# A change to a kernel

A Trainium2 kernel in Tile. Each change is traced through the code before it is run; then its result is given, and at the end why.

## The inputs

From the reference program:

~~~python
D_MODEL = 2048
BATCH = 1
SEQ = 256
DEPTH = 2
N_MIXERS = 2
N_CONV_LAYERS = (DEPTH + 1) // 2
N_DN_LAYERS = DEPTH // 2
CONV_KERNEL = 31
DN_HEAD_K = 128
DN_HEAD_V = 128
DN_NUM_K_HEADS = D_MODEL // DN_HEAD_K
DN_NUM_V_HEADS = 2 * DN_NUM_K_HEADS
DN_KEY_DIM = DN_NUM_K_HEADS * DN_HEAD_K
DN_VALUE_DIM = DN_NUM_V_HEADS * DN_HEAD_V
DN_QKV_DIM = 2 * DN_KEY_DIM + DN_VALUE_DIM
DN_IN_DIM = DN_QKV_DIM + DN_VALUE_DIM + 4 * DN_NUM_V_HEADS
DN_SHORT_CONV = 5
CHUNK = 64
FFN_HIDDEN = ((8 * D_MODEL // 3 + 255) // 256) * 256
RMS_EPS = 1e-6
LN_EPS = 1e-5
kernel_name = "hybrid_conformer_gdn_encoder"
~~~

The reference program's inputs, by name, type and shape:

~~~text
x: float32 [1, 256, 2048]
mix_norm: float32 [2, 2048]
ffn_norm: float32 [2, 2048]
final_norm: float32 [2048]
cv_w_pw1: float32 [1, 2048, 4096]
cv_b_pw1: float32 [1, 4096]
cv_w_dw: float32 [1, 31, 2048]
cv_b_dw: float32 [1, 2048]
cv_ln_g: float32 [1, 2048]
cv_ln_b: float32 [1, 2048]
cv_w_pw2: float32 [1, 2048, 2048]
cv_b_pw2: float32 [1, 2048]
dn_w_in: float32 [1, 2048, 12416]
dn_w_conv: float32 [1, 5, 8192]
dn_a_log: float32 [1, 2, 32]
dn_dt_bias: float32 [1, 2, 32]
dn_norm_w: float32 [1, 128]
dn_w_out: float32 [1, 4096, 2048]
ffn_w_gate_up: float32 [2, 2048, 11264]
ffn_w_down: float32 [2, 5632, 2048]
~~~

## The kernel

This version passes the check below. Parts that the changes do not touch are left out, as marked.

~~~python
from contextlib import ExitStack, nullcontext
import concourse.bass as bass
import concourse.tile as tile
from concourse import mybir
from concourse._compat import with_exitstack
F32 = mybir.dt.float32
F32R = mybir.dt.float32r
AF = mybir.ActivationFunctionType
ALU = mybir.AluOpType
AX = mybir.AxisListType
P = 128
S = 256
D = 2048
KD = D // P
FFN = 5632
KF = FFN // P
NKH = 16
NVH = 32
TAPS = 31
CK = 8
CS = 4
NEG = -1.0e30
PSB = {"lin": 3, "sum": 1, "a": 1, "b": 2, "g": 1}
HP = 550
OUT0 = 26
LAST = 2500
ORDER = "q0 zzz q1 zzzzzzzz q2 v0 q3 zzz v1 q4 v2 q5 zzz v3 q6 v4 q7 zzz v5 v6 zzzz v7 zzzzzzzz".split()
LAG = 6
STEP = 3
CHAIN = 1200
FIRST = 4
SHIFTED = 6
NPE = [5] * 12 + [6, 6, 6, 13]
NPOOL = [11] * 12 + [11, 11, 11, 4]
NDIAG = 16
WP = 800
RAW = 3
HI = 4
XB = 6
FIRSTS = 4
PRE = 4
MORE = 2
PAR = {}
_n = 0
for _name, _w in (
    ("mixn", 2 * KD), ("ffnn", 2 * KD), ("finn", KD), ("bpw1", 2 * KD),
    ("bdw", KD), ("lng", KD), ("lnb", KD), ("bpw2", KD), ("wcv", 64 * 5), ("nw", 1),
    ("alog", 1), ("dtb", 1), ("wdw", KD * TAPS),
):
    PAR[_name] = _n
    _n += _w
NPAR = _n
CST = {}
NRES = PAR["wdw"]
_n = 0
for _name, _w in (
    ("ident", P), ("ones", P), ("le", P), ("ge", P), ("lt", P), ("gt", P), ("maskf", P), ("maskb", P),
    ("sel", 16), ("bmask", 4), ("fm", 1), ("bm", 1), ("sgn", 1), ("mhalf", 1),
    ("eps6", 1), ("eps5", 1),
# ... lines 60 to 62 left out
NCST = _n
def fv(ap, off, *dims):
    return bass.AP(ap.tensor, ap.offset + off, [list(ap.ap[0]), *[list(d) for d in dims]])
class Trunk:
    def __init__(self, ctx, tc, x, par, cst, pw1, pw2, win, wout, gu, dn, out):
# ... lines 68 to 70 left out
        nc = self.nc
        pool = lambda name, **kw: ctx.enter_context(tc.tile_pool(name=name, bufs=1, **kw))
        self.cp = pool("const")
        self.wp = pool("weights")
        self.sp = pool("small")
        self.xp = pool("acts")
        self.ps = pool("psum", space=bass.MemoryType.PSUM)
        self.uid = 0
        self.pending = None
        self.tasks = None
        self.ahead = self.more = None
        self.split_ahead = []
        self.turn = False
        self.parts, self.nsplit = None, 0
        self.cst = self.cp.tile([P, NCST], F32, name="cst_sb")
        self.par = self.cp.tile([P, NRES], F32, name="par_sb")
        self.dram = pool("scratch", space=bass.MemoryType.DRAM)
        self.h_d = self.dram.tile([P, KD, S], F32, name="h_d")
    def new_h(self):
        self.hs = ExitStack()
        hp = self.hs.enter_context(self.tc.tile_pool(name=self.nm("resid"), bufs=1))
        self.h = [hp.tile([P, S], F32, tag=f"h{k}", name=self.nm(f"h{k}")) for k in range(KD)]
    def load_h(self, src, a=0, b=KD):
        for k in range(a, b):
            self.nc.sync.dma_start(self.h[k], src[:, k, :])
    def load_first(self, srcs):
        nc = self.nc
        raws = [self.raw_tile() for _ in range(2 * len(srcs))]
        part = lambda c, a, b: [
            nc.sync.dma_start(raws[c // CK * len(srcs) + i][:, (a + c % CK) * P : (b + c % CK) * P],
                              s[:, (c + a) * P : (c + b) * P]) for i, s in enumerate(srcs)]
        self.load_h(self.x, 0, 1)
        nc.scalar.dma_start(self.par, self.par_d[:, :NRES])
        part(0, 0, CS)
        self.load_h(self.x, 1, CS)
        part(CS, 0, CS)
        self.load_h(self.x, CS, CK)
        part(CK, 0, CK)
        self.load_h(self.x, CK, KD)
        nc.sync.dma_start(self.cst, self.cst_d)
        self.ahead = [raws[: len(srcs)], raws[len(srcs) :]]
    def free_h(self):
        self.hs.close()
    def nm(self, base):
        self.uid += 1
        return f"{base}_{self.uid}"
    def c(self, name, i=0, n=None):
        w = n if n is not None else 1
        return self.cst[:, CST[name] + i : CST[name] + i + w]
    def mat(self, name):
        return self.cst[:, CST[name] : CST[name] + P]
    def p(self, name, i=0):
        return self.par[:, PAR[name] + i : PAR[name] + i + 1]
    def raw_tile(self):
        self.turn = not self.turn
        pool = self.more if self.more is not None and self.turn else self.wp
        return pool.tile([P, CK * P], F32, tag="raw", bufs=RAW, name=self.nm("raw"))
    def raw_weights(self, src, k0, n):
        raw = self.raw_tile()
        self.raw_dma = self.nc.sync.dma_start(raw[:, : n * P], src[:, k0 * P : (k0 + n) * P])
        return raw
    def halves(self, raw, i, n, pool=None):
        nc = self.nc
        r = raw[:, i * P : (i + n) * P]
        self.nsplit += 1
        bufs = XB if pool else HI
        if self.parts is not None and self.nsplit % 3 == 0:
            pool, bufs = self.parts, MORE
        hi, lo = ((pool or self.wp).tile([P, CS * P], F32R, tag=t, bufs=bufs, name=self.nm(t))[:, : n * P] for t in ("hi", "lo"))
        with self.tc.high_priority(WP):
            nc.scalar.copy(hi, r)
            nc.vector.tensor_tensor(lo, r, hi.bitcast(F32), op=ALU.subtract)
        return [(hi[:, x * P : (x + 1) * P], lo[:, x * P : (x + 1) * P]) for x in range(n)]
    def products(self, srcs, kt, acts, wide=False, tags=("lin",), pool=None, order=None):
        nc = self.nc
        order = order or range(kt)
        accs = [self.ps.tile([P, 512], F32, tag=t, bufs=PSB[t], name=self.nm("acc")) for t in tags]
        for k0 in range(0, kt, CK):
            n = min(CK, kt - k0)
            raws = self.ahead.pop(0) if self.ahead else [self.raw_weights(s, k0, n) for s in srcs]
            for i in range(0, n, CS):
                m = min(CS, n - i)
                ws = [self.split_ahead.pop(0) if self.split_ahead else self.halves(r, i, m, pool) for r in raws]
                for x in range(k0 + i, k0 + i + m):
                    k = order[x]
                    a = acts[k]
                    first, last = x == 0, x == kt - 1
                    for acc, w in zip(accs, ws):
                        hi, lo = w[k - k0 - i]
                        if wide:
                            if not first:
                                nc.tensor.matmul(acc[:, S:], lo, a[:, :S], start=False, stop=False)
                            nc.tensor.matmul(acc, hi, a, start=first, stop=last)
                            if first:
                                nc.tensor.matmul(acc[:, S:], lo, a[:, :S], start=False, stop=False)
                        else:
                            nc.tensor.matmul(acc[:, :S], hi, a[:, :S], start=first, stop=False)
                            nc.tensor.matmul(acc[:, :S], hi, a[:, S:], start=False, stop=False)
                            nc.tensor.matmul(acc[:, :S], lo, a[:, :S], start=False, stop=last)
                if self.tasks is not None:
                    self.step()
        if self.pending is not None:
            with self.tc.high_priority(HP):
                self.rstd = self.pending()
            self.pending = None
        return [(acc[:, :S], acc[:, S:]) if wide else acc[:, :S] for acc in accs]
    def spawn(self, task):
        self.tasks.append([self.now, task])
    def step(self):
        self.now += 1
        for t in list(self.tasks):
            if t[0] <= self.now:
                with self.tc.high_priority(CHAIN):
                    n = next(t[1], None)
                if n is None:
                    self.tasks.remove(t)
                else:
                    t[0] = self.now + n
    def linear(self, src, kt, acts, wide=False):
        return self.products([src], kt, acts, wide)[0]
    def split(self, dst, src, eng=None):
        nc = self.nc
        nc.scalar.copy(dst[:, :S], src)
        (eng or nc.vector).tensor_tensor(dst[:, S:], src, dst[:, :S].bitcast(F32), op=ALU.subtract)
    def norm_begin(self):
        self.ss = self.sp.tile([P, S], F32, tag="ss", bufs=2, name=self.nm("ss"))
        self.ss_n = 0
        self.xs = [None] * KD
    def norm_tile(self, k, wname, wi, prep=True, first=None):
# ... lines 200 to 202 left out
        if prep:
            xs = self.xp.tile([P, 2 * S], F32R, tag=f"xs{k}", name=self.nm(f"xs{k}"))
# ... lines 205 to 212 left out
        if self.ss_n:
            sq = (first or self.sp).tile([P, S], F32, tag="m" if first else "sq", bufs=4 if first else 1, name=self.nm("sq"))
        last = not prep and k == KD - 1
# ... lines 216 to 218 left out
        else:
            (nc.vector if last else nc.gpsimd).tensor_tensor(sq, h, h, op=ALU.mult)
        self.rest = sq if last else None
        if last:
            self.warm(AF.Sqrt, self.ss)
        elif self.ss_n:
            (nc.vector if first else nc.gpsimd).tensor_tensor(self.ss, self.ss, sq, op=ALU.add)
        self.ss_n += 1
    def token_sum(self, *ts):
        acc = self.ps.tile([P, S], F32, tag="sum", bufs=PSB["sum"], name=self.nm("tsum"))
        for n, t in enumerate(ts):
            self.nc.tensor.matmul(acc, self.mat("ones"), t, start=(n == 0), stop=(n == len(ts) - 1))
        return acc
    def warm(self, func, after):
        t = self.sp.tile([P, 1], F32, tag="warm", bufs=1, name=self.nm("warm"))
        self.nc.scalar.activation(t, after[:, :1], func)
    def rsqrt(self, src, scale, eps, then=None, out=None):
        nc = self.nc
        r = self.sp.tile([P, S], F32, tag="rstd", bufs=2, name=self.nm("rstd"))
        nc.scalar.activation(r, src, AF.Sqrt, scale=scale, bias=eps)
        if then is not None:
            self.warm(then, r)
        out = r if out is None else out
        nc.vector.reciprocal(out, r)
        return out
    def norm_end(self):
        ss = [self.ss] if self.rest is None else [self.ss, self.rest]
        self.pending = lambda: self.rsqrt(self.token_sum(*ss), 1.0 / D, self.c("eps6"))
    def conv_module(self, next_norm):
        nc, tc, sp = self.nc, self.tc, self.sp
        self.new_h()
        self.load_first([self.pw1[0], self.pw1[KD]])
        with tc.tile_pool(name="conv", bufs=1, reuse_waits="tile") as cv:
            self.norm_begin()
            with tc.high_priority(HP):
                for k in range(KD):
                    self.norm_tile(k, "mixn", 0, first=cv)
            self.norm_end()
            xs = self.xs
            new = lambda tag, bufs: cv.tile([P, S], F32, tag=tag, bufs=bufs, name=self.nm(tag))
            half = TAPS // 2
            wdw = cv.tile([P, KD * TAPS], F32, name="wdw")
            nc.sync.dma_start(wdw, self.par_d[:, NRES:])
            ups = []
            for i in range(4):
                up = cv.tile([P, S + 2 * half], F32, name=f"up{i}")
                nc.gpsimd.memset(up[:, :half], 0.0)
                nc.gpsimd.memset(up[:, half + S :], 0.0)
                ups.append(up)
            us, ds = [], []
            shift = None
            sums = {}
            def add(key, t, n, last):
                if n == 0:
                    tag = "a" if key == "s1" else "sum"
                    sums[key] = self.ps.tile([P, S], F32, tag=tag, bufs=PSB[tag], name=self.nm(key))
                nc.tensor.matmul(sums[key], self.mat("ones"), t, start=(n == 0), stop=last)
            def second(j):
                d = us[j]
                if j < SHIFTED:
                    nc.gpsimd.tensor_tensor(d, d, shift, op=ALU.subtract)
                if j >= FIRST:
                    add("s1", d, j - FIRST, j == KD - 1)
                sq = new("lsq", 2)
                self.sq_done = nc.scalar.activation(sq, d, AF.Square)
                add("s2", sq, j, j == KD - 1)
                ds.append(d)
            for j in range(KD):
                if j == 0:
                    pa, pg = self.products([self.pw1[j], self.pw1[KD + j]], KD, xs, tags=("lin", "lin"))
                else:
                    pa = self.linear(self.pw1[j], KD, xs)
                rstd = self.rstd
                ta, tg = new("ta", 2), new("tg", 2)
                up = ups[j % 4]
                u = up[:, half : half + S]
# ... lines 295 to 297 left out
                with tc.high_priority(LAST if j == KD - 1 else 0):
                    nc.vector.tensor_tensor(tg, pg, rstd, op=ALU.mult)
                    nc.scalar.activation(tg, tg, AF.Sigmoid, bias=self.p("bpw1", KD + j))
                    nc.vector.scalar_tensor_tensor(u, ta, self.p("bpw1", j), tg, op0=ALU.add, op1=ALU.mult)
                    w = lambda t: wdw[:, j * TAPS + t : j * TAPS + t + 1]
                    x = lambda t: up[:, t : t + S]
                    acc = new(f"a{j}", 1)
                    npe, npool = NPE[j], NPOOL[j]
                    own = None
                    if j == KD - 1:
                        own = self.ps.tile([P, S], F32, tag="b", bufs=PSB["b"], name=self.nm("own"))
                    diags = []
                    for t in range(2, 2 + npe):
                        g = cv.tile([P, P], F32, tag="diag", bufs=NDIAG, name=self.nm("diag"))
                        nc.scalar.activation(g, self.mat("ident"), AF.Copy, scale=w(t))
                        diags.append(g)
                    r = [self.ps.tile([P, S], F32, tag=g, bufs=PSB[g], name=self.nm("r")) for g in ("b", "g")]
                    for n, g in enumerate(diags):
                        nc.tensor.matmul(r[0], g, x(2 + n), start=(n == 0), stop=(n == npe - 1))
                    if j < SHIFTED:
                        nc.scalar.activation(r[1], x(1), AF.Copy, scale=w(1))
                    else:
                        nc.vector.scalar_tensor_tensor(r[1], x(1), w(1), shift, op0=ALU.mult, op1=ALU.subtract)
                    nc.scalar.activation(acc, x(0), AF.Identity, scale=w(0), bias=self.p("bdw", j))
                    for t in range(2 + npe, 2 + npe + npool):
                        m = new("m", 4)
                        scaled = nc.scalar.activation(m, x(t), AF.Copy, scale=w(t))
                        nc.gpsimd.tensor_tensor(acc, acc, m, op=ALU.add)
                    rs = (own, r[1]) if own else r
                    for n, t in enumerate(range(2 + npe + npool, TAPS)):
                        o = rs[n % 2]
                        if n == 0 and own:
                            nc.vector.tensor_scalar(o, x(t), w(t), None, op0=ALU.mult)
                        else:
                            nc.vector.scalar_tensor_tensor(o, x(t), w(t), o, op0=ALU.mult, op1=ALU.add)
                    if own:
                        self.more = cv
                        with tc.issue_after(self.raw_dma.ins):
                            raws = [self.raw_weights(self.pw2[c], 0, CK) for c in range(FIRSTS)]
                        pre = [None] * FIRSTS
                        def highs(c):
                            r = raws[c][:, : CS * P]
                            hi, lo = (cv.tile([P, CS * P], F32R, tag=t, bufs=XB, name=self.nm(t)) for t in ("hi", "lo"))
                            nc.scalar.copy(hi, r)
                            pre[c] = (r, hi, lo)
                        def weights(c, after):
                            r, hi, lo = pre[c]
                            with tc.issue_after(after.ins):
                                nc.vector.tensor_tensor(lo, r, hi.bitcast(F32), op=ALU.subtract)
                            pre[c] = [(hi[:, x * P : (x + 1) * P], lo[:, x * P : (x + 1) * P]) for x in range(CS)]
                        with tc.issue_after(scaled.ins):
                            for c in range(PRE):
                                highs(c)
                    if own:
                        part = new("part", 1)
                        nc.vector.tensor_copy(part, own)
                        for o in (r[1], r[0]):
                            t = nc.vector.tensor_tensor(part, o, part, op=ALU.add)
                        weights(0, t)
                        t = nc.vector.tensor_tensor(acc, acc, part, op=ALU.add)
                        weights(1, t)
                        weights(2, t)
                    else:
                        for o in r:
                            nc.vector.tensor_tensor(acc, acc, o, op=ALU.add)
                us.append(acc)
                if j < FIRST:
                    add("s1", acc, j, j == FIRST - 1)
                if j == KD - 1:
                    self.warm(AF.Sqrt, tg)
                if j == FIRST - 1:
                    shift = new("shift", 1)
                    nc.scalar.activation(shift, sums["s1"], AF.Copy, scale=1.0 / (FIRST * P))
                    for i in range(FIRST):
                        second(i)
                elif j >= FIRST:
                    second(j)
            dm, dq, var = new("dm", 1), new("dq", 1), new("var", 1)
            lr, ml = (self.ps.tile([P, S], F32, tag="b", bufs=PSB["b"], name=self.nm("ln")) for _ in range(2))
            order = range(KD)
            ys = [cv.tile([P, 2 * S], F32R, tag=f"y{j}", name=self.nm("y")) for j in order]
            with tc.high_priority(HP), tc.manual_schedule(engines={mybir.EngineType.DVE, mybir.EngineType.Activation}):
                nc.vector.tensor_scalar(dm, sums["s1"], 1.0 / D, None, op0=ALU.mult)
                nc.scalar.activation(dq, sums["s1"], AF.Square, scale=1.0 / D)
                known = nc.vector.scalar_tensor_tensor(var, sums["s2"], 1.0 / D, dq, op0=ALU.mult, op1=ALU.subtract)
                rt = self.sp.tile([P, S], F32, tag="rstd", bufs=2, name=self.nm("rstd"))
                nc.scalar.activation(rt, var, AF.Sqrt, scale=1.0, bias=self.c("eps5"))
                self.warm(AF.Silu, rt)
                nc.vector.reciprocal(lr, rt)
                nc.vector.tensor_tensor(ml, dm, lr, op=ALU.mult)
                for n in range(KD + 4):
                    if n < KD:
                        nc.vector.tensor_tensor(ds[n], ds[n], lr, op=ALU.mult)
                    if 0 <= n - 1 < KD:
                        d = ds[n - 1]
                        ml_done = nc.vector.tensor_tensor(d, d, ml, op=ALU.subtract)
                        ml_done = ml_done if n < 5 else ml_kept
                        ml_kept = ml_done
                        nc.scalar.activation(d, d, AF.Silu, scale=self.p("lng", n - 1), bias=self.p("lnb", n - 1))
                    if 0 <= n - 2 < KD:
                        nc.scalar.copy(ys[n - 2][:, :S], ds[n - 2])
                    if 0 <= n - 4 < KD:
                        y = ys[n - 4]
                        nc.vector.tensor_tensor(y[:, S:], ds[n - 4], y[:, :S].bitcast(F32), op=ALU.subtract)
            self.norm_begin()
            weights(3, known)
            with tc.issue_after(ml_done.ins):
                self.ahead, self.split_ahead = [raws], pre[:PRE]
                first = self.products(self.pw2[:FIRSTS], KD, ys, wide=True, tags=("lin", "lin", "lin", "g", "a")[:FIRSTS], pool=cv, order=order)
            self.more = None
            self.turn = False
            for j in range(KD):
                a0, a1 = first[j] if j < FIRSTS else self.linear(self.pw2[j], KD, ys, wide=True)
                nc.vector.scalar_tensor_tensor(
                    self.h[j], a0, self.p("bpw2", j), self.h[j], op0=ALU.add, op1=ALU.add)
                nc.vector.tensor_tensor(self.h[j], a1, self.h[j], op=ALU.add)
                self.norm_tile(j, *next_norm)
            self.norm_end()
    def ffn(self, layer, next_norm, prep=True, store=False):
        nc, tc, sp = self.nc, self.tc, self.sp
        xs = self.xs
        with tc.tile_pool(name=f"ffn{layer}", bufs=1, reuse_waits="tile") as fp:
            hid = []
            for j in range(KF):
                self.more = fp if j > 1 else None
                new = lambda tag: fp.tile([P, S], F32, tag=tag, bufs=2, name=self.nm(tag))
                g0, g1 = self.linear(self.gu[layer, j], KD, xs, wide=True)
                rstd = self.rstd
                tg, tu, hf = new("tg"), new("tu"), new("hf")
                nc.scalar.copy(tg, g1)
                nc.vector.tensor_tensor(tg, g0, tg, op=ALU.add)
                nc.vector.tensor_tensor(tg, tg, rstd, op=ALU.mult)
                nc.scalar.activation(tg, tg, AF.Silu)
                nc.gpsimd.tensor_tensor(tg, tg, rstd, op=ALU.mult)
                u0, u1 = self.linear(self.gu[layer, KF + j], KD, xs, wide=True)
                nc.scalar.copy(tu, u1)
                nc.vector.tensor_tensor(tu, u0, tu, op=ALU.add)
                nc.vector.tensor_tensor(hf, tu, tg, op=ALU.mult)
                hs = fp.tile([P, 2 * S], F32R, tag=f"hs{j}", name=self.nm("hs"))
                self.split(hs, hf)
                hid.append(hs)
            self.norm_begin()
            for j in range(KD):
                for acc in self.linear(self.dn[layer, j], KF, hid, wide=True):
                    nc.vector.tensor_tensor(self.h[j], acc, self.h[j], op=ALU.add)
                if store:
                    nc.sync.dma_start(self.h_d[:, j, :], self.h[j])
                self.norm_tile(j, *next_norm, prep=prep)
            self.more = None
            self.norm_end()
    def deltanet(self, next_norm):
# ... lines 449 to 451 left out
        self.c_d = dram.tile([NVH, 2 * S], F32, name="c_d")
        self.a_d = [dram.tile([P, 1024], F32, name=f"a_d{v}") for v in range(NVH)]
        self.z_d = [dram.tile([P, S], F32, name=f"z_d{v}") for v in range(NVH)]
        self.y_d = [dram.tile([P, S], F32, name=f"y_d{v}") for v in range(NVH)]
        G = NKH // 2
        with (tc.tile_pool(name="dn0", bufs=1, reuse_waits="tile") as d0,
              tc.tile_pool(name="dn1", bufs=1, reuse_waits="tile") as d1):
# ... lines 459 to 462 left out
            self.v, self.gated, self.inv, self.rt, self.heads_done = {}, 0, {}, {}, [False] * G
            xd = {}
            for what in ORDER:
                n = int(what[1:]) if what[0] in "qv" else 0
                if what[0] == "q":
                    self.dn_qk(n, xd)
                elif what[0] == "v":
                    for i in range(4 * n, 4 * n + 4):
# ... lines 471 to 481 left out
        with (tc.tile_pool(name="out0", bufs=1, reuse_waits="tile") as o0,
              tc.tile_pool(name="out1", bufs=1, reuse_waits="tile") as o1):
            ys = []
            for v in range(NVH):
                y = o0.tile([P, S], F32, tag="y", bufs=4, name=self.nm("y"))
                nc.sync.dma_start(y, self.y_d[v])
                t = (o0 if v < OUT0 else o1).tile([P, 2 * S], F32R, tag=f"ys{v}", name=self.nm("ys"))
                self.split(t, y)
                ys.append(t)
            self.norm_begin()
            first = self.products(self.wout[:3], NVH, ys, wide=True, tags=("lin", "lin", "lin"))
            for j in range(KD):
                for acc in first[j] if j < 3 else self.linear(self.wout[j], NVH, ys, wide=True):
                    nc.vector.tensor_tensor(self.h[j], acc, self.h[j], op=ALU.add)
                self.norm_tile(j, *next_norm)
            self.norm_end()
    DN = {
        "t": (S, 2), "u": (S, 2), "th": (S, 2), "s2": (S, 3), "qk": (S, 4), "sq": (S, 2), "kk": (4 * P, 1), "kq": (4 * P, 1),
        "cb": (2 * S, 2), "e": (768, 2), "am": (1024, 2), "ar": (1024, 2), "zr": (S, 4), "xd": (16 * P, 2),
        "w0": (1024, 1), "pd": (1024, 1), "F": (256, 1), "pb": (16 * P, 2), "z32": (8 * P, 1), "z64": (8 * P, 1), "bl": (8 * 64, 1),
        "w1s": (S, 2), "w2s": (S, 2), "rx": (S, 2), "ot": (S, 4), "on": (S, 2), "v": (S, 6),
        "stk": (1024, 1), "tri": (1024, 1), "na": (1, 1), "nwh": (1, 1), "dg": (128, 1), "cr": (64, 1),
        "os": (8, 2), "rt": (24, 4), "rs": (S, 1),
    }
    EARLY = {"stk", "tri", "z32", "z64", "bl", "xd", "w0", "pd", "F", "cb", "e", "am", "kk", "kq", "qk", "rs", "sq"}
    def d(self, tag, rows=P):
        n, bufs = self.DN[tag]
        pool = self.d0 if tag in self.EARLY else self.d1
        return pool.tile([rows, n], F32, tag=tag, bufs=bufs, name=self.nm(tag))
    def pst(self, tag, rows=P):
        n, bufs = S if tag in ("b", "sum") else 4 * P, PSB[tag]
        return self.ps.tile([rows, n], F32, tag=tag, bufs=bufs, name=self.nm("ps" + tag))
    def dn_setup(self):
        nc = self.nc
        self.filled = False
        self.S, self.T = self.d("stk"), self.d("tri")
# ... lines 518 to 527 left out
    def dn_gates(self):
        nc = self.nc
        V = nc.vector
        acc = self.linear(self.win[96], KD, self.xs)
        y, e, r, s, m, q = self.d("t"), self.d("u"), self.d("th"), self.d("s2"), self.d("th"), self.d("s2")
        V.tensor_tensor(y, acc, self.rstd, op=ALU.mult)
        V.tensor_scalar(y, y, self.c("sgn"), self.p("dtb"), op0=ALU.mult, op1=ALU.add)
        V.scalar_tensor_tensor(e, y, -1.0, y, op0=ALU.mult, op1=ALU.max)
        nc.scalar.activation(e, e, AF.Exp, scale=-1.0)
        V.tensor_scalar(m, y, 0.0, None, op0=ALU.max)
        V.tensor_scalar(r, e, 2.0, None, op0=ALU.add)
# ... lines 539 to 548 left out
        for b in range(2):
            nc.tensor.transpose(tp[:, b * P : (b + 1) * P], m[:, b * P : (b + 1) * P], self.mat("ident"))
        gt = self.d("v")
        nc.scalar.copy(gt, tp)
        gt = gt.rearrange("p (b r) -> p b r", b=2)
        mats = (self.mat("le"), self.mat("ge"))
        ct = self.pst("b")
        for d in range(2):
# ... lines 557 to 579 left out
        acc = self.linear(self.win[n], KD, self.xs)
        t, u = self.d("t"), self.d("u")
        w = lambda i: self.p("wcv", n * 5 + i)
        nc.vector.tensor_tensor(t, acc, self.rstd, op=ALU.mult)
        nc.scalar.activation(u, t, AF.Copy, scale=w(2))
# ... lines 585 to 590 left out
    def silu2(self, u, tag):
        nc = self.nc
        th, s2 = self.d("th"), self.d(tag)
        nc.scalar.activation(th, u, AF.Tanh, scale=0.5)
        nc.vector.scalar_tensor_tensor(s2, th, 1.0, u, op0=ALU.add, op1=ALU.mult)
        return s2
    def dn_qk(self, g, xd):
        nc = self.nc
        act, sqs = [], []
        self.spawn(self.dn_norm(g, act, sqs, xd))
        for r in range(4):
            s2 = self.short_conv((r % 2) * NKH + 2 * g + r // 2)
            sq = self.d("sq")
            nc.scalar.activation(sq, s2, AF.Square)
            act.append(s2)
            sqs.append((self.now, sq))
    def dn_norm(self, g, act, sqs, xd):
        nc = self.nc
        ss = None
# ... lines 610 to 638 left out
    def dn_front(self, g, qk, xds):
        nc = self.nc
        xd = xds[g] = self.d("xd")
        for h in range(2):
# ... lines 643 to 655 left out
            for w in range(2):
# ... lines 657 to 679 left out
                nc.sync.dma_start(self.a_d[v], a)
    def dn_fill(self, x, xd):
        while self.filled:
            yield 1
        self.filled = x == 1
        for q in range(4):
            pr = slice(32 * q, 32 * q + 32)
            for d in range(2):
                blocks = fv(xd[pr], d * 8 * P + 32 * q, (2 * P, 4), (P, 2), (1, 32))
                self.nc.scalar.activation(fv(self.S[pr], 32 * (16 * x + 2 * d), (128, 4), (32, 2), (1, 32)), blocks, AF.Copy, scale=-1.0)
            yield 1
    def dn_lanes(self, inv):
        nc = self.nc
        V, S, T = nc.vector, self.S, self.T
# ... lines 694 to 696 left out
        def turned(dst, src):
            for a in range(0, 32, 8):
                nc.scalar.activation(nt(dst, a, 8), tr(src, a, 8), AF.Copy, scale=bm)
# ... lines 700 to 705 left out
        at = lambda r, c: c * 32 + r
        R = S
        V.tensor_copy(fv(T, at(0, 1), (66, 16)), fv(L, at(0, 1), (66, 16)))
        F = self.d("F")
# ... lines 710 to 720 left out
        for s in (4, 8, 16):
            for p in range(16 // s):
                b = 2 * s * p
                F = self.d("F")
# ... lines 725 to 750 left out
    def dn_inverse(self, x, xd, tt, tb):
        nc = self.nc
        V, A = nc.vector, nc.scalar
        z32, z64, bl, pb = self.z32, self.z64, self.bl, self.pb[x]
        rows = lambda a, n: slice(32 * a, 32 * (a + n))
        copy = lambda dst, src: A.copy(dst, src)
# ... lines 757 to 770 left out
        def each(lhs, rhs, n, es=range(8)):
            o = self.pst("a")
            for m, e in enumerate(es):
                nc.tensor.matmul(o[:, m * n : (m + 1) * n], lhs[:, e * P : (e + 1) * P], rhs(e), start=True, stop=True)
            return o
# ... lines 776 to 789 left out
        for d in range(2):
            r = rows(2 * d, 2)
            A.copy(blocks(z64, r, 64 * (1 - d), 64), fv(o[r], 0, (64, 8), (1, 64)))
        yield STEP
        for h in range(2):
            o = each(z64, lambda e: fv(pb, (4 * (e // 2) + e % 2) * P + 64, (2 * P - 64, 2), (1, 64)), P, range(4 * h, 4 * h + 4))
            for d in range(2):
                r = rows(2 * d, 2)
                V.tensor_copy(pbv(r, d, 64 * (1 - d), 64, 2 * h, 2), fv(o[r], 64 * d, (2 * P, 2), (P, 2), (1, 64)))
            yield STEP
    def dn_heads(self, g):
        nc = self.nc
        blk = lambda t, m: t[:, m * P : (m + 1) * P]
        while g not in self.inv or (g and not self.heads_done[g - 1]) or any(4 * g + i not in self.v for i in range(4)):
            yield 1
        pb, rt = self.inv.pop(g), self.rt.pop(g)
        ot, os = [None] * 4, self.d("os")
        def two(terms):
            o = self.pst("b")
            for b, (l, r) in enumerate(terms):
                nc.tensor.matmul(blk(o, b), l, r, start=True, stop=True)
            return o
        def head(i):
            v = self.v.pop(4 * g + i)
            inv = lambda m: blk(pb, 4 * i + m)
            ar = self.d("ar")
            nc.sync.dma_start(ar, self.a_d[4 * g + i])
            w1, w2, rx = self.d("w1s"), self.d("w2s"), self.d("rx")
            nc.scalar.copy(w1, two(((inv(0), blk(v, 0)), (inv(3), blk(v, 1)))))
            yield
            o = two(((blk(ar, 7), blk(w1, 1)), (blk(ar, 6), blk(w1, 0))))
            nc.vector.tensor_tensor(rx, v, o[:, :S], op=ALU.subtract)
            yield
            nc.scalar.copy(w2, two(((inv(2), blk(rx, 0)), (inv(1), blk(rx, 1)))))
            yield
            fa, ba, fb, bb = blk(w1, 0), blk(w2, 0), blk(w2, 1), blk(w1, 1)
            o = self.pst("b")
            for b, terms in ((0, ((1, fa), (3, ba), (5, bb))), (1, ((0, fa), (2, fb), (4, bb)))):
                for n, (l, r) in enumerate(terms):
                    nc.tensor.matmul(blk(o, b), blk(ar, l), r, start=(n == 0), stop=(n == 2))
            t = self.d("ot")
            nc.scalar.copy(t, o[:, :S])
            for b in range(2):
                nc.scalar.activation(blk(o, b), blk(t, b), AF.Square, accum_out=os[:, 2 * i + b : 2 * i + b + 1])
            ot[i] = t
            yield
        for h in range(2):
            for _ in zip(head(2 * h), head(2 * h + 1)):
                yield STEP
        self.heads_done[g] = True
        osv, rq = fv(os, 0, (4, 2), (2, 2), (1, 2)), fv(rt, 8, (2, 2), (0, 2), (4, 2))
        nc.vector.tensor_tensor(osv, osv, rq, op=ALU.mult)
        nc.vector.tensor_tensor(osv, osv, rq, op=ALU.mult)
        nc.vector.tensor_scalar(os, os, P ** -2.0, self.c("eps6"), op0=ALU.mult, op1=ALU.add)
        nc.gpsimd.tensor_tensor(os, os, self.c("mhalf").broadcast_to([P, 8]), op=ALU.pow)
        nc.vector.tensor_tensor(osv, osv, rq, op=ALU.mult)
        for i in range(4):
            for b in range(2):
                nc.scalar.activation(blk(ot[i], b), blk(ot[i], b), AF.Copy, scale=os[:, 2 * i + b : 2 * i + b + 1])
        zs = []
        for i in range(4):
            while self.gated <= 4 * g + i:
                yield 1
            zs.append(self.d("zr"))
            nc.sync.dma_start(zs[i], self.z_d[4 * g + i])
        yield STEP + 1
        for i in range(4):
            tp = self.pst("b")
            for b in range(2):
                nc.tensor.transpose(blk(tp, b), blk(ot[i], b), self.mat("ident"))
            on = self.d("on")
            nc.scalar.activation(on, tp, AF.Copy, scale=self.nwh)
            z = zs[i]
            nc.vector.tensor_tensor(z, on, z, op=ALU.mult)
            nc.sync.dma_start(self.y_d[4 * g + i], z)
            yield 1
    def dn_v(self, n):
        self.spawn(self.dn_turn(n, self.short_conv(2 * NKH + n), self.now + LAG))
    def dn_turn(self, n, s2, at):
        nc = self.nc
        while self.now < at or n // 4 not in self.rt:
            yield 1
        tp = self.pst("g")
        for b in range(2):
            nc.tensor.transpose(tp[:, b * P : (b + 1) * P], s2[:, b * P : (b + 1) * P], self.mat("ident"))
        v, rt = self.d("v"), self.rt[n // 4]
        for b in range(2):
            c = slice(b * P, (b + 1) * P)
            i = 16 + 4 * b + n % 4 // 2 * 2 + 1
            nc.scalar.activation(v[:, c], tp[:, c], AF.Copy, scale=rt[:, i : i + 1])
        self.v[n] = v
    def dn_gate(self, n):
        nc = self.nc
        acc = self.linear(self.win[64 + n], KD, self.xs)
        z = self.d("t")
        nc.vector.tensor_tensor(z, acc, self.rstd, op=ALU.mult)
        nc.sync.dma_start(self.z_d[n], self.silu2(z, "s2"))
    def finish(self):
        nc = self.nc
        for k in range(KD):
            nc.scalar.activation(self.h[k], self.h[k], AF.Copy, scale=self.p("finn", k))
        own = self.ps.tile([P, S], F32, tag="b", bufs=PSB["b"], name=self.nm("own"))
        ss = [self.ss, self.rest]
        self.rsqrt(self.token_sum(*ss), 1.0 / D, self.c("eps6"), None, own)
        rstd = self.sp.tile([P, S], F32, tag="rstd", bufs=2, name=self.nm("rstd"))
        nc.scalar.copy(rstd, own)
        for k in range(KD):
            o = self.h[k]
            if k % 4 == 1:
                nc.gpsimd.tensor_tensor(o, o, rstd, op=ALU.mult)
            else:
                nc.vector.tensor_tensor(o, o, own, op=ALU.mult)
            (nc.sync if k % 2 else nc.scalar).dma_start(self.out[:, k, :], o)
        self.free_h()
@with_exitstack
def trunk_kernel(ctx: ExitStack, tc: tile.TileContext, x, par, cst, pw1, pw2, win, wout, gu, dn, out):
    t = Trunk(ctx, tc, x, par, cst, pw1, pw2, win, wout, gu, dn, out)
    t.conv_module(("ffnn", 0))
    t.ffn(0, ("mixn", KD), store=True)
    t.deltanet(("ffnn", KD))
    t.ffn(1, ("finn", 0), prep=False)
    t.finish()
def constants():
# ... lines 913 to 915 left out
    a, b = i[:, None], i[None, :]
    put = lambda name, v: c.__setitem__((slice(None), slice(CST[name], CST[name] + v.shape[1])), v)
    put("ident", (a == b) * np.float32(1))
    put("ones", np.ones((P, P), np.float32))
# ... lines 920 to 930 left out
    put("sel", np.tile(np.eye(4, dtype=np.float32).reshape(1, 16), (P, 1)))
# ... lines 932 to 962 left out
def kernel(**inputs):
# ... lines 964 to 968 left out
    args = [
        nc.dram_tensor(f"in_{n}", a.shape, mybir.dt.from_np(a.dtype), kind="ExternalInput").ap()
        for n, a in arrays.items()
    ]
    args.append(nc.dram_tensor("out_0", (P, KD, S), F32, kind="ExternalOutput").ap())
# ... lines 974 to 979 left out
~~~

## The check

Each version is built for the chip and then run in the instruction-level simulator with its race detector on. The run must end, and the outputs must be finite and agree with the reference within bounds. A version can fail by a data race, a semaphore race, a deadlock, NaN or inf, wrong values, a read of memory that it has not written, or a refusal by the build. The simulator fills memory that was never written with NaN and refuses most reads of bytes that still belong to an earlier tile. Tile gives a tile its slot at its first write; tiles of one tag take their slots in the order in which the code first writes them, while other ready work may be reordered; a deadlock over slots is found when the kernel is built.

## Change 1, to the kernel above

~~~diff
--- before.py
+++ after.py
@@ -30,15 +30,16 @@
 CHAIN = 1200
 FIRST = 4
 SHIFTED = 6
-NPE = [5] * 12 + [6, 6, 6, 13]
-NPOOL = [11] * 12 + [11, 11, 11, 4]
+NPE = [5] * 12 + [6, 6, 6, 12]
+NPOOL = [11] * 12 + [11, 11, 11, 6]
 NDIAG = 16
 WP = 800
 RAW = 3
 HI = 4
-XB = 6
-FIRSTS = 4
-PRE = 4
+XB = 7
+FIRSTS = 5
+PRE = 5
+FILL = 26
 MORE = 2
 PAR = {}
 _n = 0
@@ -80,6 +81,7 @@
         self.tasks = None
         self.ahead = self.more = None
         self.split_ahead = []
+        self.more_raw = RAW
         self.turn = False
         self.parts, self.nsplit = None, 0
         self.cst = self.cp.tile([P, NCST], F32, name="cst_sb")
@@ -124,7 +126,7 @@
     def raw_tile(self):
         self.turn = not self.turn
         pool = self.more if self.more is not None and self.turn else self.wp
-        return pool.tile([P, CK * P], F32, tag="raw", bufs=RAW, name=self.nm("raw"))
+        return pool.tile([P, CK * P], F32, tag="raw", bufs=self.more_raw if pool is self.more else RAW, name=self.nm("raw"))
     def raw_weights(self, src, k0, n):
         raw = self.raw_tile()
         self.raw_dma = self.nc.sync.dma_start(raw[:, : n * P], src[:, k0 * P : (k0 + n) * P])
@@ -272,7 +274,7 @@
                 if n == 0:
                     tag = "a" if key == "s1" else "sum"
                     sums[key] = self.ps.tile([P, S], F32, tag=tag, bufs=PSB[tag], name=self.nm(key))
-                nc.tensor.matmul(sums[key], self.mat("ones"), t, start=(n == 0), stop=last)
+                self.summed = nc.tensor.matmul(sums[key], self.mat("ones"), t, start=(n == 0), stop=last)
             def second(j):
                 d = us[j]
                 if j < SHIFTED:
@@ -331,7 +333,7 @@
                         else:
                             nc.vector.scalar_tensor_tensor(o, x(t), w(t), o, op0=ALU.mult, op1=ALU.add)
                     if own:
-                        self.more = cv
+                        self.more, self.turn, self.more_raw = cv, True, 2
                         with tc.issue_after(self.raw_dma.ins):
                             raws = [self.raw_weights(self.pw2[c], 0, CK) for c in range(FIRSTS)]
                         pre = [None] * FIRSTS
@@ -340,31 +342,30 @@
                             hi, lo = (cv.tile([P, CS * P], F32R, tag=t, bufs=XB, name=self.nm(t)) for t in ("hi", "lo"))
                             nc.scalar.copy(hi, r)
                             pre[c] = (r, hi, lo)
-                        def weights(c, after):
+                            return hi
+                        def weights(c, after=None):
                             r, hi, lo = pre[c]
-                            with tc.issue_after(after.ins):
+                            with tc.issue_after(after.ins) if after else nullcontext():
                                 nc.vector.tensor_tensor(lo, r, hi.bitcast(F32), op=ALU.subtract)
                             pre[c] = [(hi[:, x * P : (x + 1) * P], lo[:, x * P : (x + 1) * P]) for x in range(CS)]
                         with tc.issue_after(scaled.ins):
+                            self.warm(AF.Sqrt, m)
                             for c in range(PRE):
-                                highs(c)
+                                pre_hi = highs(c)
                     if own:
                         part = new("part", 1)
                         nc.vector.tensor_copy(part, own)
                         for o in (r[1], r[0]):
-                            t = nc.vector.tensor_tensor(part, o, part, op=ALU.add)
+                            nc.vector.tensor_tensor(part, o, part, op=ALU.add)
+                        t = nc.vector.tensor_tensor(acc, acc, part, op=ALU.add)
                         weights(0, t)
-                        t = nc.vector.tensor_tensor(acc, acc, part, op=ALU.add)
                         weights(1, t)
-                        weights(2, t)
                     else:
                         for o in r:
                             nc.vector.tensor_tensor(acc, acc, o, op=ALU.add)
                 us.append(acc)
                 if j < FIRST:
                     add("s1", acc, j, j == FIRST - 1)
-                if j == KD - 1:
-                    self.warm(AF.Sqrt, tg)
                 if j == FIRST - 1:
                     shift = new("shift", 1)
                     nc.scalar.activation(shift, sums["s1"], AF.Copy, scale=1.0 / (FIRST * P))
@@ -372,6 +373,10 @@
                         second(i)
                 elif j >= FIRST:
                     second(j)
+            idle = self.ps.tile([P, 512], F32, tag="lin", bufs=PSB["lin"], name=self.nm("idle"))
+            with tc.issue_after(self.summed.ins):
+                for n in range(FILL):
+                    nc.tensor.matmul(idle, pre_hi[:, :P], pre_hi, start=True, stop=True)
             dm, dq, var = new("dm", 1), new("dq", 1), new("var", 1)
             lr, ml = (self.ps.tile([P, S], F32, tag="b", bufs=PSB["b"], name=self.nm("ln")) for _ in range(2))
             order = range(KD)
@@ -385,26 +390,31 @@
                 self.warm(AF.Silu, rt)
                 nc.vector.reciprocal(lr, rt)
                 nc.vector.tensor_tensor(ml, dm, lr, op=ALU.mult)
-                for n in range(KD + 4):
+                mul = lambda n: n < KD and nc.vector.tensor_tensor(ds[n], ds[n], lr, op=ALU.mult)
+                def sub(n):
                     if n < KD:
-                        nc.vector.tensor_tensor(ds[n], ds[n], lr, op=ALU.mult)
-                    if 0 <= n - 1 < KD:
-                        d = ds[n - 1]
-                        ml_done = nc.vector.tensor_tensor(d, d, ml, op=ALU.subtract)
-                        ml_done = ml_done if n < 5 else ml_kept
-                        ml_kept = ml_done
-                        nc.scalar.activation(d, d, AF.Silu, scale=self.p("lng", n - 1), bias=self.p("lnb", n - 1))
-                    if 0 <= n - 2 < KD:
-                        nc.scalar.copy(ys[n - 2][:, :S], ds[n - 2])
-                    if 0 <= n - 4 < KD:
-                        y = ys[n - 4]
-                        nc.vector.tensor_tensor(y[:, S:], ds[n - 4], y[:, :S].bitcast(F32), op=ALU.subtract)
-            self.norm_begin()
-            weights(3, known)
-            with tc.issue_after(ml_done.ins):
+                        self.begun = nc.vector.tensor_tensor(ds[n], ds[n], ml, op=ALU.subtract)
+                        nc.scalar.activation(ds[n], ds[n], AF.Silu, scale=self.p("lng", n), bias=self.p("lnb", n))
+                        nc.scalar.copy(ys[n][:, :S], ds[n])
+                def low(n):
+                    nc.vector.tensor_tensor(ys[n][:, S:], ds[n], ys[n][:, :S].bitcast(F32), op=ALU.subtract)
+                mul(0)
+                sub(0)
+                weights(3)
+                mul(1)
+                low(0)
+                sub(1)
+                weights(4)
+                begun = self.begun
+                for n in range(1, KD):
+                    mul(n + 1)
+                    low(n)
+                    sub(n + 1)
+            weights(2, known)
+            with tc.issue_after(begun.ins):
                 self.ahead, self.split_ahead = [raws], pre[:PRE]
                 first = self.products(self.pw2[:FIRSTS], KD, ys, wide=True, tags=("lin", "lin", "lin", "g", "a")[:FIRSTS], pool=cv, order=order)
-            self.more = None
+            self.more, self.more_raw = None, RAW
             self.turn = False
             for j in range(KD):
                 a0, a1 = first[j] if j < FIRSTS else self.linear(self.pw2[j], KD, ys, wide=True)
@@ -497,7 +507,7 @@
             self.norm_end()
     DN = {
         "t": (S, 2), "u": (S, 2), "th": (S, 2), "s2": (S, 3), "qk": (S, 4), "sq": (S, 2), "kk": (4 * P, 1), "kq": (4 * P, 1),
-        "cb": (2 * S, 2), "e": (768, 2), "am": (1024, 2), "ar": (1024, 2), "zr": (S, 4), "xd": (16 * P, 2),
+        "cb": (2 * S, 2), "e": (768, 2), "am": (1024, 2), "ar": (1024, 2), "zr": (S, 1), "xd": (16 * P, 2),
         "w0": (1024, 1), "pd": (1024, 1), "F": (256, 1), "pb": (16 * P, 2), "z32": (8 * P, 1), "z64": (8 * P, 1), "bl": (8 * 64, 1),
         "w1s": (S, 2), "w2s": (S, 2), "rx": (S, 2), "ot": (S, 4), "on": (S, 2), "v": (S, 6),
         "stk": (1024, 1), "tri": (1024, 1), "na": (1, 1), "nwh": (1, 1), "dg": (128, 1), "cr": (64, 1),
@@ -846,20 +856,17 @@
         for i in range(4):
             for b in range(2):
                 nc.scalar.activation(blk(ot[i], b), blk(ot[i], b), AF.Copy, scale=os[:, 2 * i + b : 2 * i + b + 1])
-        zs = []
+        yield STEP + 1
         for i in range(4):
             while self.gated <= 4 * g + i:
                 yield 1
-            zs.append(self.d("zr"))
-            nc.sync.dma_start(zs[i], self.z_d[4 * g + i])
-        yield STEP + 1
-        for i in range(4):
             tp = self.pst("b")
             for b in range(2):
                 nc.tensor.transpose(blk(tp, b), blk(ot[i], b), self.mat("ident"))
             on = self.d("on")
             nc.scalar.activation(on, tp, AF.Copy, scale=self.nwh)
-            z = zs[i]
+            z = self.d("zr")
+            nc.sync.dma_start(z, self.z_d[4 * g + i])
             nc.vector.tensor_tensor(z, on, z, op=ALU.mult)
             nc.sync.dma_start(self.y_d[4 * g + i], z)
             yield 1
~~~

### Trace

1. Hunks in order.
   - Constants: NPE[15] 13→12, NPOOL[15] 4→6, XB 6→7, FIRSTS and PRE 4→5, FILL = 26.
   - `raw_tile` uses `self.more_raw` as the slot count for tag "raw" in pool `more`.
   - `add` keeps its last matmul in `self.summed`.
   - The last conv trip sets `self.more, self.turn, self.more_raw = cv, True, 2`. `highs` returns `hi`, `weights` may have no predecessor, the Sqrt warm moves, and weights(2) leaves that block.
   - A new PSUM tile `idle` (tag "lin") takes 26 matmuls.
   - The LN loop is rewritten as `mul`, `sub`, `low`. A `self.norm_begin()` line is removed.
   - "zr" goes from 4 slots to 1, and its load moves into the gating loop.

2. Tap counts for j = 15. Diagonals cover t = 2..13 (12 taps) and the pool loop covers t = 14..19 (6). The rest is `range(20, TAPS)`, 11 taps, and taps 0 and 1 are separate: 2+12+6+11 = 31. The rest starts with n = 0 into `own` by `tensor_scalar`, so `own` is written before it is read. NDIAG 16 holds 12. Every tap is counted once.

3. `idle`. `pre_hi` is the hi tile of c = 4, F32R [128, 512], written by `nc.scalar.copy(hi, r)`. The stationary operand is 128 columns, the moving operand 512, and the output [128, 512] fp32 is one 2 KiB bank. The operands are in SBUF and the output in PSUM. Each matmul has start=True, and nobody reads the result. "lin" has 3 slots: `idle` takes one, and the third "lin" acc of `products` waits for the last of the 26 matmuls, which stands earlier in the TensorE stream. No cycle arises here.

4. Accumulators for FIRSTS = 5: tags lin, lin, lin, g, a. "g" last held r[1] of j = 15, last read in the `part` adds. "a" held `sums["s1"]`, read by `dm` and `dq`. Both sets of reads come earlier in the code and depend on nothing in `products`, so these slots become free.

5. LN rewrite by hand. mul(0), sub(0), weights(3), mul(1), low(0), sub(1), weights(4); then n = 1: mul(2), low(1), sub(2); at n = 15: mul(16) is False, low(15), sub(16) does nothing. Every ds[n] gets mul, then sub, Silu and hi copy, then low. `low(n)` on VectorE reads what ScalarE wrote from `sub(n)`, always earlier in the code. weights(0) to (4) are each called once, (2) last with `known`, so pre[0..4] are lists before `pre[:PRE]`. The order is consistent.

6. Raw tiles, first batch. `self.turn = not self.turn` runs before the choice. From True: c0 gives False, so wp; c1 True, cv; c2 wp; c3 cv; c4 wp. That is three in wp (RAW = 3) and two in cv (more_raw = 2), an exact fit. The turn ends at False.

7. Question: does the second batch fit as well? KD = 16 and CK = 8, so `products` reaches k0 = 8 with `self.ahead` empty and evaluates `[self.raw_weights(s, k0, n) for s in srcs]` for five sources. `self.more` is still cv, because it is cleared only after `products`. From turn False: c0 True, cv; c1 wp; c2 cv; c3 wp; c4 cv. Three cv tiles now meet two slots.
   c0 and c2 take the slots of the first batch's c1 and c3, freed when their i = 4 halves are made. c4's DMA needs c0's or c2's new tile released.

8. When is the new c0 tile released? Its readers are `halves(r, 0, 4)` and `halves(r, 4, 4)`. The second runs in the i = 4 trip and first writes a new "hi" tile of cv (`pool=cv`; `self.parts` is None in printed conv code, so all go to cv). In code order the "hi" tiles of this batch are c0..c4 of i = 0, then c0..c4 of i = 4. Tiles of one tag are first written in that order, so c0's i = 4 hi comes after c4's i = 0 hi. That one reads c4's raw tile, which has no slot until c0 (or c2) is released.
   The circle: c4 raw → release of c0 or c2 → their i = 4 hi → c4's i = 0 hi → c4 raw. c2's i = 4 hi is later still, so it opens nothing. XB = 7 does not help, since the order within the tag closes the circle rather than the count. Before the change, four sources alternated two and two over three slots each, so this did not arise.

9. The removed `self.norm_begin()`. It made a new `ss`, set `ss_n = 0` and renewed `xs`. The new text does not call it again before the `self.norm_tile(j, *next_norm)` loop. `ss_n` is then 16 from the first norm, and `if self.ss_n` makes the first tile's square go to `sq` and be added to the old `ss`, which still holds the sums for "mixn". Some lines of `norm_tile` are left out, but the printed `elif self.ss_n:` add and `ss_n += 1` show the path. The next rstd would come from the sum of two norms: finite but wrong values, if the kernel ever ran.

10. `zr` with one slot: each trip loads z, multiplies, and stores to `y_d`; the next trip's load waits for that store. The store depends on nothing later, and `z_d` is written before the `self.gated` test passes. `on` and `tp` follow the same order. dn_heads is partly left out, but the printed loop shows no cycle.

11. `self.warm(AF.Sqrt, m)` reads m from the last pool trip, written by `scaled`. `nullcontext` is imported. Both are sound.

12. Ranking. The slot circle of steps 7 and 8 holds on every schedule that keeps the stated tag order, and it is met while the kernel is built. The stale `ss` of step 9 would give wrong values only in a run. The forecast is a deadlock over cv's "raw" slots, with wrong values as the second candidate.

Verdict before the run: it deadlocks (chance of passing: 3 in 100).

### Result

The version deadlocked.

~~~text
DeadlockException: Deadlock detected!
Tile raw_826_3997 (needed by I-3998, InstDMACopy from kernel.py::132) is waiting for a slot of tag 'raw' of pool 'conv' (bufs=2); all of that tag's slots are held by raw_822_3989, raw_824_3993.
Tile acc_857_4159 (needed by I-4166, InstMatmult from kernel.py::165) is waiting for a slot of tag 'lin' of pool 'psum' (bufs=3); all of that tag's slots are held by acc_807_3884, acc_808_3885, acc_809_3886.
Tile raw_876_4247 (needed by I-4248, InstDMACopy from kernel.py::132) is waiting for a slot of tag 'raw' of pool 'weights' (bufs=3); all of that tag's slots are held by raw_823_3991, raw_825_3995, raw_871_4221.
Tile hi_872_4223 (needed by I-4225, InstTensorCopy from kernel.py::143) is waiting for a slot of tag 'hi' of pool 'weights' (bufs=4); all of that tag's slots are held by hi_859_4162, hi_861_4174, hi_864_4188, hi_866_4200.
If the tiles on a line above must be live at the same time, raise bufs= for their tag or give some of them another tag.
  line 981, in kernel: with tile.TileContext(nc, schedule_with_timeline_sim=True) as tc:
~~~

## Trying a fix

Steps 7 and 8 found it: in the message's first line, raw_826 is c4 of the second batch, while raw_822 and raw_824, its c0 and c2, hold both `conv` slots. The turn must restart at True. Step 9's missing `norm_begin` needs restoring too.

~~~diff
--- before.py
+++ after.py
@@ -411,7 +411,8 @@
                     low(n)
                     sub(n + 1)
+            self.norm_begin()
             weights(2, known)
             with tc.issue_after(begun.ins):
-                self.ahead, self.split_ahead = [raws], pre[:PRE]
+                self.ahead, self.split_ahead, self.turn = [raws], pre[:PRE], True
                 first = self.products(self.pw2[:FIRSTS], KD, ys, wide=True, tags=("lin", "lin", "lin", "g", "a")[:FIRSTS], pool=cv, order=order)
             self.more, self.more_raw = None, RAW
~~~

Starting from True, the second batch alternates like the first: c0, c2, c4 in `weights` with three slots, c1 and c3 in `conv` with two. Each takes a first-batch slot, so no tile waits for its own batch. No slot is added, hence no space. The restored norm starts a fresh sum. Remaining risks are the left-out lines of `norm_tile`, the single `zr` slot, and a second fault hidden by the deadlock. Chance of passing: 87 in 100.

The patched version stopped with an error in the simulator.

~~~text
AssertionError: Valid range for Sqrt on the Scalar Engine is [0.0, 3.32306998946229e35], got -0.008608924
~~~

### A second try, on top of the first

The first try worked: the build no longer reports a slot deadlock, and a second fault that it hid now shows. The message says that a Sqrt on ScalarE was given -0.008608924, below 0.0. The change moved the warm-up and made it `self.warm(AF.Sqrt, m)`. `warm` takes the Sqrt of the first column of its tile. `m` is `x(t)` times `w(t)`, the last of six pool taps, and carries either sign. The old call read `tg`, which holds the Sigmoid output and is never negative. The other printed Sqrts read sums of squares, or a variance whose arithmetic the change leaves alone. The repair needs a nonnegative, written tile at the new place. `tg` is both, and `issue_after(scaled.ins)` keeps the new position without `m`.

~~~diff
--- before.py
+++ after.py
@@ -350,5 +350,5 @@
                             pre[c] = [(hi[:, x * P : (x + 1) * P], lo[:, x * P : (x + 1) * P]) for x in range(CS)]
                         with tc.issue_after(scaled.ins):
-                            self.warm(AF.Sqrt, m)
+                            self.warm(AF.Sqrt, tg)
                             for c in range(PRE):
                                 pre_hi = highs(c)
~~~

`tg` of the last trip is written by the Sigmoid before the taps and read by the product `u`; no later line overwrites it, since `ta` and `tg` get no new tiles. Its slot merely stays held a little longer, and no space is added. The Sqrt input then lies between 0 and 1. What remains is a third fault behind this one, in the shift and variance sums or in the gating loop, whose surroundings are partly left out. Chance of passing: 90 in 100.

The patched version passed the check.

The pass confirms that reading `tg` ends the Sqrt refusal, which named no line. The first patch alone had ended the slot circle, since its run reached the simulator. Nothing reads the result of the warm-up, so the second patch changes no output and only satisfies the simulator's range check. The patched version was not run on a chip. The restored `self.norm_begin()` went in with the turn, so no run shows what it does alone. No slot is added. Of the change, only the removal of `self.norm_begin()` and the new source of the warm-up are taken back. A third `conv` raw slot would also break the circle, for more space.

## Why change 1 failed

Tiles of one tag are first written in code order, so a raw slot must not wait for a hi tile that stands behind the reader of the tile asking for it. Before the change, an even source count split both batches alike.

The second fault has its own rule: a warm-up is a real activation, and the simulator checks its input against the function's range, even though nothing reads the result. Its source must stay nonnegative for Sqrt, as the Sigmoid output did.

On a chip. The build stops while the instructions are being ordered, so no program exists and nothing reaches a chip.

The trace in hindsight. Steps 7 and 8 decided it: the odd source count flips the alternation, and the tag order closes the circle. Step 9 named the lost `self.norm_begin()`. The build stopped before its wrong values could show, and the patched version restores the call, so they were never run.

Step 11 is false where it calls `self.warm(AF.Sqrt, m)` sound: it checked that `m` is written, but not its sign. Step 10 says that dn_heads is partly left out, but it is printed in full; its finding of no cycle does not depend on that. The patched version keeps step 3's `idle` and the single "zr" slot of step 10, and it passed with both.

To carry over. When a toggle spreads tiles over two pools and the batch size becomes odd, place the second batch by hand too, since its split is mirrored. Compare each pool's share with its bufs, and check whether a slot's release waits on a tile that the tag order puts later. When an activation gets a new source, check the range of its values as well as their readiness.
